# A change to a kernel

A Trainium2 kernel in raw Bass. Each change is traced through the code before it is run; then its result is given, and at the end why.

## The inputs

From the reference program:

~~~python
D_MODEL = 1024
BATCH = 1
SEQ = 512
DEPTH = 2
HEAD_DIM_ATTN = 64
N_HEADS_SB = 8
N_HEADS_DIL = 8
WIDTH_SB = N_HEADS_SB * HEAD_DIM_ATTN
WIDTH_DIL = N_HEADS_DIL * HEAD_DIM_ATTN
ATTN_WIDTH = WIDTH_SB + WIDTH_DIL
DIL_CONFIGS = ((128, 1), (512, 4), (2048, 16))
Q_BLOCK = 128
NUM_BUCKETS = 32
MAX_DISTANCE = 2048
N_HEADS_MLSTM = 8
HEAD_DIM_MLSTM = D_MODEL // N_HEADS_MLSTM
MLSTM_WIDTH = N_HEADS_MLSTM * HEAD_DIM_MLSTM
MLSTM_CHUNK = 128
CONV_WIDTH = 4
FORGET_BIAS_LO = 3.0
FORGET_BIAS_HI = 6.0
D_FF = 2816
N_EVEN = (DEPTH + 1) // 2
N_ODD = DEPTH // 2
EPS = 1e-6
RMS_EPS = 1e-6
LN_EPS = 1e-5
MIX_WIDTH = D_MODEL
POOL_WIDTH = MIX_WIDTH // 2
POOL_WINDOWS = (2, 4, 8, 16)
POOL_GROUPS = len(POOL_WINDOWS)
POOL_GROUP_DIM = POOL_WIDTH // POOL_GROUPS
SSM_WIDTH = MIX_WIDTH - POOL_WIDTH
SSM_GROUP_DIM = 16
SSM_GROUPS = SSM_WIDTH // SSM_GROUP_DIM
SSM_STATE = 64
DT_MIN = 0.001
DT_MAX = 0.1
CONV_CHANNELS = D_MODEL
CONV_KERNEL = 31
N_EVEN_2 = (DEPTH + 1) // 2
def setup_inputs(seed=0):
    out = dict(first_inputs(seed))
    for name, value in second_inputs(seed + 1).items():
        if name != "x":
            out[name + "_2"] = value
    return out
def setup_inputs(seed=0):
    import zlib
    import numpy as np
    out = dict(_drawn_inputs(seed))
    spreads = {}
    factors = {'mlstm_head_g': 21.919,
     'even_norm_2': 3.741,
     'pool_scale_2': 7.115,
     'ssm_log_dt_2': 41.688,
     'ssm_a_re_2': 64.0,
     'ssm_a_im_2': 37.752,
     'ssm_b_re_2': 55.376,
     'ssm_b_im_2': 50.432,
     'ssm_c_re_2': 54.648,
     'ssm_c_im_2': 51.72,
     'odd_norm_2': 4.361,
     'conv_b_2': 22.722,
     'conv_ln_g_2': 18.569,
     'conv_ln_b_2': 51.012}
    for name, (base, spread) in spreads.items():
        noise = np.random.default_rng([zlib.crc32(name.encode()), seed]).standard_normal(out[name].shape)
        drawn = base * np.exp(spread * noise) if base else spread * noise
        out[name] = jnp.asarray(drawn.astype(out[name].dtype))
    for name, factor in factors.items():
        out[name] = (out[name] * factor).astype(out[name].dtype)
    return out
~~~

## The kernel

This version passes the check below. Parts that the changes do not touch are left out, as marked.

~~~python
from contextlib import ExitStack
import numpy as np
import concourse.bass as bass
from concourse import mybir
F32 = mybir.dt.float32
F32R = mybir.dt.float32r
ALU = mybir.AluOpType
ACT = mybir.ActivationFunctionType
AX = mybir.AxisListType
P = 128
T = 512
D = 1024
KD = D // P
# ... lines 14 to 30 left out
CH = 2 * 16
NCH = T // STEP
# ... lines 33 to 39 left out
for _name, _kinds in (("ffn0", "f"), ("attn", "a"), ("ffn1", "f"), ("ffn2", "f"), ("mlstm", "m"),
                      ("ffn3", "f"), ("even", "e"), ("odd", "o")):
    SECTIONS += {
        "f": [(_name + ".gu", 2 * KF), (_name + ".dn", len(DN) * KD)],
        "a": [("attn.qk", 16), ("attn.v", 8), ("attn.out", 8)],
        "m": [("mlstm.qk", 16), ("mlstm.v", 8), ("mlstm.o", 8), ("mlstm.out", 8)],
        "e": [("even.in", 16), ("even.glu", 4), ("even.out", 8)],
        "o": [("odd.in", 24), ("odd.out", 8)],
    }[_kinds]
BLK, TILE = {}, {}
_b = _t = 0
for _name, _n in SECTIONS:
    BLK[_name], TILE[_name] = _b, _t
    _b += _n
    _t += KD if _name.endswith(("dn", "glu")) else _n
NBLK = dict(SECTIONS)
BLOCKS = _b
SPLIT = {}
_c = 0
for _name, _n in (("ffn0", 8), ("attn", 8), ("ffn1", 8), ("ffn2", 8), ("mlstm", 8), ("ffn3", 8), ("even", 8),
                  ("glu", 4), ("even.y", 8), ("odd", 8), ("odd.y", 8), ("final", 8)):
    SPLIT[_name] = _c
    _c += _n
TNO = {}
_c = 0
for _name, _n in SPLIT.items():
    TNO[_name] = _c
    _c += 0 if _name.startswith("ffn") or _name in ("attn", "mlstm", "even") else 4 if _name == "glu" else 8
DEFERRED = ("ffn0", "attn", "ffn1", "ffn2", "mlstm", "ffn3", "even")
X_HIGH = {_name: KD * _i for _i, _name in enumerate(DEFERRED)}
POSTS = ["ffn0", "attn", "ffn1", "ffn2", "mlstm", "ffn3"]
FOLLOWS = {"ffn0": "attn", "attn": "ffn1", "ffn1": "ffn2", "ffn2": "mlstm", "mlstm": "ffn3", "ffn3": "even"}
EVENT = {"ffn0.pre": 0, "odd.pre": 2 * len(POSTS) + 1, "odd.ln": 2 * len(POSTS) + 2, "final": 2 * len(POSTS) + 3}
# ... lines 73 to 81 stand in the diff
                  ("ssm_d", 4), ("conv_b", 8), ("ln_g", 8), ("ln_b", 8), ("head_g", 8), ("conv_w", 31 * 8),
                  ("tap_w", 64), ("mconv_w", 4 * 16), ("log_dt", 16), ("a_re", 16), ("a_im", 16), ("b_i", 1), ("b_f", 1)):
    VEC[_name] = _c
    _c += _n
NVEC = _c
GCOL = {"ffn0.pre": 0, "ffn0.post": 8, "attn.pre": 16, "attn.post": 24, "ffn1.pre": 32, "ffn1.post": 40,
        "ffn2.pre": 48, "ffn2.post": 56, "mlstm.pre": 64, "mlstm.post": 72, "ffn3.pre": 80, "ffn3.post": 88,
        "even.pre": VEC["even_norm"], "odd.pre": VEC["odd_norm"], "final": VEC["final_norm"]}
C_ID, C_TRI, C_ONE, C_INV = 0, P, 2 * P, 3 * P
C_STACK = C_INV + 64
NCONST = C_STACK + ROWS_TAP
ODD, _of = [], {"v": 0, "g": 0, "z": 0}
for _kind in "vgvgvgvgzvgvgzvgvgzzzzzz":
    ODD.append((_kind, _of[_kind]))
    _of[_kind] += 1
GATE_AT = {c: b for b, (kind, c) in enumerate(ODD) if kind == "g"}
def skewed(scratch):
    w = HEADS * STRIP_W
    return bass.AP(tensor=scratch.tensor, offset=scratch.offset + w + P - 1,
                   ap=[[w - 1, P], [STRIP_W, HEADS], [1, T]])
def build(nc, x_in, weights, vecs, consts, rel_bias, buckets, w_gates, pool_w, bst, cst, scratch, turn, park, out):
    ctx = ExitStack()
    with ctx:
        def sem(name):
            return ctx.enter_context(nc.semaphore(name))
        def chunks(ap, n=None):
            return ap.rearrange("p (a n) -> p a n", n=n or T)
# ... lines 109 to 123 left out
        hf_f = place("hf", HF, 4096)
        hf = chunks(hf_f[:, :])
# ... lines 126 to 147 left out
        sg = hf[:, 0:2, :]
        ht = hf[:, 2:4, :]
# ... lines 150 to 161 left out
        x_sq, root, rate_post, rate_pre, both = (cols[:, 4 * j:4 * j + 4] for j in range(5))
# ... lines 163 to 187 left out
        banks = ctx.enter_context(nc.psum_tensor("banks", [P, 8, T], F32))
        lin = [banks[:, i, :] for i in range(4)]
# ... lines 190 to 192 left out
        cols_summed = sem("cols_summed")
# ... lines 194 to 205 left out
        blocks_done = sem("blocks_done")
        tiles_freed = sem("tiles_freed")
# ... lines 208 to 211 left out
        acc_ready = sem("acc_ready")
        branch_sq = sem("branch_sq")
# ... lines 214 to 331 left out
        FREE0 = 4
        def g_of(name, c):
            col = GCOL[name] + c
            return vec[:, col:col + 1]
        def high_part(act, name, s, k=0):
            if isinstance(k, int) and BLK[name] + k + s + AHEAD >= BLOCKS:
                return
            slot = (s + AHEAD) % RING
            act.wait_ge(w_loaded[slot], 16 * (BLK[name] // RING + (s + AHEAD) // RING + 1) + 4 * k)
            act.activation(wh[:, slot, :], raw[:, slot, :], ACT.Copy).then_inc(w_hi, 1)
        def low_part(pool, name, s, k=0):
            if isinstance(k, int) and BLK[name] + k + s + AHEAD >= BLOCKS:
                return
            slot = (s + AHEAD) % RING
            pool.wait_ge(w_hi, BLK[name] + s + AHEAD + 1 + k)
            pool.tensor_tensor(wl[:, slot, :], raw[:, slot, :], wh_f[:, slot, :],
                               ALU.subtract).then_inc(w_split, 1)
        def first_high(act, b):
            act.wait_ge(w_loaded[b], 16)
            act.activation(wh[:, b, :], raw[:, b, :], ACT.Copy).then_inc(w_hi, 1)
# ... lines 352 to 361 left out
        def split_high(act, key, section=None, chunks_=range(KD)):
            for c in chunks_:
                act.wait_ge(t_ready, TNO[key] + c + 1)
                act.activation(xh[:, c, :], hf[:, c, :], ACT.Copy).then_inc(hi_ready, 1)
                if c == 4 and section:
                    high_part(act, section, 0)
        def split_low(pool, key, section=None, chunks_=range(KD)):
            for c in chunks_:
                pool.wait_ge(hi_ready, SPLIT[key] + c + 1)
                if c == 3 and key in DEFERRED[1:]:
                    pool.wait_ge(cols_summed, EVENT[key + ".pre"] + 1)
                pool.tensor_tensor(xl[:, c, :], hf[:, c, :], xh_f[:, c, :], ALU.subtract).then_inc(xn_ready, 1)
                if c == 4 and section:
                    low_part(pool, section, 0)
# ... lines 376 to 391 left out
        def strip_scalar(act):
            act.wait_ge(prep_pe, 1)
            act.activation(lines[0:HEADS, :].rearrange("p (a n) -> p a n", a=2),
                           banks[0:HEADS, 4:6, 0:320], ACT.Copy).then_inc(prep_act, 1)
# ... lines 396 to 404 left out
        def rates_scalar(act):
# ... lines 406 to 408 left out
            act.activation(col(SI), col(PHI), ACT.Sin, scale=TWO_PI).then_inc(prep_act, 1)
            act.activation(col(S2), col(PHI), ACT.Sin, scale=TWO_PI / 2).then_inc(prep_act, 1)
# ... lines 411 to 416 left out
        def prep_vector(dve):
# ... lines 418 to 421 left out
            dve.memset(negones[:, :], -1.0).then_inc(tiles_freed, FREE0)
# ... lines 423 to 471 left out
        def evac(eng, name, n, fn):
            with eng.Fori(0, n // 4) as i:
                for m in range(4):
                    high_part(eng, name, m, 4 * i)
                    eng.wait_ge(blocks_done, BLK[name] + m + 1 + 4 * i)
# ... lines 477 to 504 left out
        def values_out(act, half):
            act.wait_ge(blocks_done, BLK["attn.v"] + 4 * half + 4)
            act.wait_ge(tiles_freed, FREE0 + TILE["attn.v"] + 4 * half)
            for t in range(4):
                act.activation((va, vd)[half][:, t, :], banks[:, 4 + t, :], ACT.Copy,
                               scale=rate_pre[:, t:t + 1]).then_inc(tiles_freed, 1)
        def attention_in_scalar(act):
            for c in range(16):
                if c:
                    high_part(act, "attn.qk", c % 4, c - c % 4)
                if c == 4:
                    act.wait_ge(mask_loaded, 16)
                    act.wait_ge(xn_ready, SPLIT["attn"] + 8)
                    act.activation(ident_r, ident, ACT.Copy).then_inc(mask_turned, 1)
                    act.activation(later_r, later_mask, ACT.Copy).then_inc(mask_turned, 1)
# ... lines 520 to 522 left out
        def attention_in_vector(dve):
            dve.wait_ge(spread, EVENT["attn.pre"] + 1)
            link(dve, dve.tensor_copy(rstd[:, :], banks[:, 6, :]))
            for c in range(16):
                dve.wait_ge(blocks_done, BLK["attn.qk"] + c + 1)
# ... lines 528 to 553 left out
        def attention_tensor(pe, value_tiles, out_chunks):
# ... lines 555 to 574 left out
            def logits_and_scores(u):
                if u == 0:
                    pe.wait_ge(tiles_freed, FREE0 + TILE["attn.v"])
# ... lines 578 to 641 left out
            for u in range(UNITS + 2):
# ... lines 643 to 658 left out
                if u < UNITS:
                    suffix_sums(u, (1, 2, 3))
                    if u == 0:
                        pe.wait_ge(tiles_freed, FREE0 + TILE["attn.v"] + 8)
# ... lines 663 to 665 left out
        def attention_scalar(act):
# ... lines 667 to 688 left out
            def copy_turned(u, j):
# ... lines 690 to 693 left out
                act.activation(pT[u % 2][:, 0:qb + 1, P * qb:P * (qb + 1)],
                               banks[:, TURN_BANK[j], 0:P * (qb + 1)].rearrange("p (a n) -> p a n", n=P),
                               ACT.Copy).then_inc(a_tc, 1)
            def high_of(signal, bank, pair):
                act.wait_ge(signal, 2 * pair + 2)
                act.activation(xh[:, pair + 4 * (bank - 6), :], banks[:, bank, :], ACT.Copy).then_inc(a_oh, 1)
# ... lines 700 to 807 left out
        cbuf = [hf[:, j, :] for j in range(2)]
# ... lines 809 to 813 left out
        fac = [hf[:, 4 + e, :] for e in range(2)]
# ... lines 815 to 845 left out
        def mlstm_tensor(pe, memory_out):
# ... lines 847 to 885 left out
            pe.wait_ge(tiles_freed, FREE0 + TILE["mlstm.o"] + 8)
# ... lines 887 to 905 left out
        def mlstm_scalar(act):
            act.wait_ge(xn_ready, SPLIT["mlstm"] + 8)
            act.wait_ge(gates_loaded, 32)
            act.activation(gates_hi, vec[:, 0:GATES * KD], ACT.Copy, scale=0.0).then_inc(gates_high, 1)
            act.wait_ge(gates_high, 1)
            given = wg[:, :].rearrange("p (k g c) -> p g k c", k=KD, g=2)
            for g in range(2):
                last = act.activation(both_gates(gates_hi)[g], given[:, g], ACT.Copy)
            last.then_inc(gates_high, 1)
            def gate_step(n):
                if n == 0:
# ... lines 917 to 919 left out
                    act.activation(e_row, e_row, ACT.Exp, scale=-1.0).then_inc(g_act, 1)
# ... lines 921 to 923 left out
                elif n == 2:
                    act.wait_ge(g_vec, 2)
                    act.activation(e_row, e_row, ACT.Exp, scale=-1.0).then_inc(g_act, 1)
            def conv_out(i):
                for m in range(4):
# ... lines 929 to 933 left out
                    act.wait_ge(tiles_freed, FREE0 + TILE["mlstm.qk"] + 4 * i + m + 1)
# ... lines 935 to 938 left out
            for half in range(2):
# ... lines 940 to 943 left out
                act.wait_ge(blocks_done, BLK["mlstm.v"] + 4 * half + 4)
                for t in (3, 0, 1, 2):
                    act.activation(mv[:, t, T * half:T * (half + 1)], banks[:, V_BANKS[t] if half else t, :],
                                   ACT.Copy, scale=rate_pre[:, t:t + 1]).then_inc(tiles_freed, 1)
            def decays(u):
                act.wait_ge(m_dm, u + 1)
                act.activation(dm[u % 3], dm[u % 3], ACT.Exp, scale=-1.0).then_inc(m_d, 1)
# ... lines 951 to 956 left out
            def square_of(u):
# ... lines 958 to 960 left out
                act.activation(num_sq[u % 2], banks[:, 4 + u % 2, :], ACT.Square).then_inc(m_sqr, 1)
# ... lines 962 to 964 left out
            def high_of(u):
                act.wait_ge(m_fin, u + 1)
                act.activation(xh[:, u, :], fac[u % 2], ACT.Copy).then_inc(m_hh, 1)
# ... lines 968 to 978 left out
        SCALED_O = POSTS.index("mlstm")
        def mlstm_vector(dve):
# ... lines 981 to 987 left out
            dve.wait_ge(spread, EVENT["mlstm.pre"] + 1)
            link(dve.tensor_copy(rstd[:, :], banks[:, 6, :]))
            with dve.Fori(0, 4) as i:
                for m in range(4):
                    dve.wait_ge(blocks_done, BLK["mlstm.qk"] + 4 * i + m + 1)
# ... lines 993 to 1019 left out
            def scale_o(b):
                dve.wait_ge(blocks_done, BLK["mlstm.o"] + b + 1)
# ... lines 1022 to 1135 left out
        def by_tile(buf, n=NCH):
# ... lines 1137 to 1141 left out
        def gains_vector(dve):
# ... lines 1143 to 1150 left out
            def times(dst, u, v):
                link(tt(col(TA), u[0], v[0], ALU.mult))
                link(tt(col(TB), u[1], v[1], ALU.mult))
                link(tt(dst[0], col(TA), col(TB), ALU.subtract))
                link(tt(col(TA), u[0], v[1], ALU.mult))
                link(tt(col(TB), u[1], v[0], ALU.mult))
                link(tt(dst[1], col(TA), col(TB), ALU.add))
# ... lines 1158 to 1227 left out
        def piece_scalar(act, i):
            one, two = piece_pair(i)
            act.wait_ge(piece_made, i + 1)
            if i < 4:
                act.activation(one, one, ACT.Sin, scale=TWO_PI)
                act.activation(two, two, ACT.Sin, scale=TWO_PI).then_inc(piece_sin, 1)
# ... lines 1234 to 1236 left out
        def parked_piece(sp, kind, q, dst, signal):
            sp.dma_start(dst.rearrange("p (b n) -> p b n", n=T),
                         park[4 * kind:4 * kind + 4, :, T * q:T * (q + 1)].rearrange("b p n -> p b n")
                         ).then_inc(signal, 16)
        def tables_back(sp):
            for slot in range(3):
                sp.wait_ge(piece_out[slot], 64)
            for q, dst in enumerate((sin_f, cos_f)):
                parked_piece(sp, 0, q, dst, tables_in)
# ... lines 1246 to 1253 left out
        def even_in_tensor(pe, first_three):
            name = "even.in"
            def dense(m):
                pe.wait_ge(w_split, BLK[name] + m + 1)
                if m >= 4:
                    pe.wait_ge(tiles_freed, FREE0 + TILE[name] + m - 3)
# ... lines 1260 to 1276 left out
            def kernels():
                for n in range(NSTATE_T):
                    if n % 8 == 0:
                        pe.wait_ge(s_state, 3 + n // 8)
                    dst = banks[0:CH, 4 + n // 4, NCH * (n % 4):NCH * (n % 4 + 1)]
                    for q in range(2):
                        b0 = b_raw[q][:, CH * n:CH * (n + 1)]
                        pe.matmul(dst[:, 0:CH], b0, c_raw[q][:, CH * n:CH * (n + 1)], start=(q == 0), stop=(q == 1),
                                  skip_group_check=True)
                    for q in range(2):
                        b0 = b_raw[q][:, CH * n:CH * (n + 1)]
                        last = pe.matmul(dst[:, CH:NCH], b0, tile_of(lag_f[q], n)[:, 0:NCH - CH], start=(q == 0),
# ... lines 1289 to 1291 left out
            def outputs(b):
                for j in range(4):
                    n = 4 * b + j
                    dst = banks[:, 4 + b, NCH * j:NCH * (j + 1)]
                    pe.matmul(dst, tile_of(toep_f, n), tile_of(ut_f, n), start=True, stop=False,
                              skip_group_check=True)
                    for q in range(2):
                        last = pe.matmul(dst[:, 1:NCH], tile_of(lag_f[q], n), tile_of(state[q], n)[:, 0:NCH - 1],
# ... lines 1300 to 1302 left out
            spread_rate(pe, EVENT["even.pre"], rate_pre, 6)
# ... lines 1304 to 1333 left out
        def even_tensor(pe):
# ... lines 1335 to 1341 left out
            pe.wait_ge(tiles_freed, FREE0 + TILE["even.glu"])
            for b in range(2):
                pe.wait_ge(w_split, BLK["even.glu"] + b + 1)
# ... lines 1345 to 1350 left out
            for b in range(2):
# ... lines 1352 to 1356 left out
                last.then_inc(blocks_done, 1)
            for b in range(2, 4):
                pe.wait_ge(w_split, BLK["even.glu"] + b + 1)
                pe.wait_ge(tiles_freed, FREE0 + TILE["even.glu"] + 2 * b - 2)
# ... lines 1361 to 1364 left out
                last.then_inc(blocks_done, 1)
        def even_scalar(act):
# ... lines 1367 to 1369 left out
            for m in range(16):
# ... lines 1371 to 1374 left out
                act.wait_ge(blocks_done, BLK["even.in"] + m + 1)
                if m < 4:
                    act.wait_ge(e_scaled, m + 2)
                    act.activation(uin[:, m, :].rearrange("p (s c) -> p c s", s=STEP),
                                   lin[m].rearrange("p (c s) -> p c s", s=STEP), ACT.Copy).then_inc(tiles_freed, 1)
                else:
                    act.activation(uz[:, m, :], lin[m % 4], ACT.Copy).then_inc(tiles_freed, 1)
                if m in (4, 5):
                    for g in range(4 * m - 16, 4 * m - 12):
                        half, q, r = g // 4, g // 2 % 2, g % 2
                        act.wait_ge(b_turned, g + 1)
                        act.activation(lag_f[q][:, T * (2 * half + r):T * (2 * half + r + 1)],
                                       banks[:, 4 + 2 * q + r, :], ACT.Copy).then_inc(b_taken, 1)
                if m == 11:
                    for g in range(4):
                        act.wait_ge(k_made, g + 1)
                        act.activation(toep_f[0:CH, T * g:T * (g + 1)], banks[0:CH, 4 + g, :],
                                       ACT.Copy).then_inc(k_taken, 1)
# ... lines 1393 to 1396 left out
                if m == 12:
                    for b in range(4):
                        act.wait_ge(y_made, b + 1)
                        act.activation(ut_f[:, T * b:T * (b + 1)], banks[:, 4 + b, :], ACT.Copy).then_inc(y_taken, 1)
# ... lines 1401 to 1404 left out
            for c in range(4):
                act.wait_ge(t_ready, TNO["glu"] + c + 1)
                act.activation(y_hi[:, c, :], uin[:, c, :], ACT.Copy).then_inc(hi_ready, 1)
            gate(6)
            gate(7)
            for b in range(4):
                high_part(act, "even.glu", b)
                if b >= 2:
                    act.wait_ge(tiles_freed, FREE0 + TILE["even.glu"] + 2 * b - 2)
                act.wait_ge(blocks_done, BLK["even.glu"] + b + 1)
# ... lines 1415 to 1419 left out
        def squares_between(act, n, section):
            act.activation(unused(), inv_d, ACT.Sqrt)
            for c in range(KD + 1):
                if c:
                    act.wait_ge(tiles_freed, FREE0 + TILE[section] + c)
                    act.activation(hf[:, c - 1, :], x[:, c - 1, :], ACT.Square).then_inc(x_squared, 1)
                if c < KD:
                    high_part(act, section, c % 4, c - c % 4)
        def residual(dve, name, nxt):
            for c in range(KD + 1):
                if c < KD:
                    dve.wait_ge(blocks_done, BLK[name] + c + 1)
# ... lines 1432 to 1434 left out
        def add_square(dve, name, c):
            dve.wait_ge(x_squared, 8 * {"ffn0.pre": 0, "odd.pre": 1, "final": 2}[name] + c + 1)
            if c > 1:
                dve.wait_ge(acc_ready, ADDED[name] + c - 1)
            buf = gauge0 if name == "ffn0.pre" else hf
            dve.tensor_tensor(acc[:, :], buf[:, 0, :] if c == 1 else acc[:, :], buf[:, c, :],
                              ALU.add).then_inc(acc_ready, 1)
        def even_vector(dve):
            ts, tt, stt = dve.tensor_scalar, dve.tensor_tensor, dve.scalar_tensor_tensor
            dve.wait_ge(spread, EVENT["even.pre"] + 1)
            dve.tensor_copy(acc[:, :], banks[:, 6, :]).then_inc(e_scaled, 1)
            dve.wait_ge(e_scaled, 1)
            for m in range(4):
                dve.wait_ge(blocks_done, BLK["even.in"] + m + 1)
# ... lines 1449 to 1489 left out
            for g, w in enumerate((2, 4, 8, 16)):
                u_g = uin[:, 4 + g, :]
                src, k = u_g, 1
                while k < w:
                    dst = win[steps % 2]
                    dve.tensor_copy(dst[:, 0:k], src[:, 0:k])
                    tt(dst[:, k:T], src[:, k:T], src[:, 0:T - k], ALU.add).then_inc(e_win, 1)
                    steps += 1
                    dve.wait_ge(e_win, steps)
                    src, k = dst, 2 * k
# ... lines 1500 to 1509 left out
            for g in range(4):
# ... lines 1511 to 1513 left out
                stt(hf[:, g, :], banks[:, 4 + g % 2, :], vec[:, c0:c0 + 1], zin[:, g, :],
                    ALU.mult, ALU.mult).then_inc(t_ready, 1)
            for b in range(4):
                dve.wait_ge(e_sig, b + 1)
                tt(hf[:, 4 + b, :].rearrange("p (c s) -> p c s", s=STEP),
                   lin[2 * (b % 2)].rearrange("p (s c) -> p c s", s=STEP),
                   sig_e[b % 2].rearrange("p (s c) -> p c s", s=STEP), ALU.mult).then_inc(tiles_freed, 2)
                dve.wait_ge(tiles_freed, FREE0 + TILE["even.glu"] + 2 * b + 2)
                dve.wait_ge(e_gate, 5 + b)
                tt(hf[:, 4 + b, :], hf[:, 4 + b, :], zin[:, 4 + b, :], ALU.mult).then_inc(t_ready, 1)
            residual(dve, "even.out", "odd.pre")
        def even_load(pool):
            for dst, src in ((b_raw[0], bst[0]), (b_raw[1], bst[1]), (c_raw[0], cst[0]), (c_raw[1], cst[1])):
                pool.dma_start(dst, src).then_inc(e_loaded, 16)
            pool.iota(iota_t, [[STEP, NCH]], base=0, channel_multiplier=0,
                      allow_small_or_imprecise_dtypes=True).then_inc(iota_ready, 1)
        def even_pool(pool):
# ... lines 1531 to 1537 left out
            def rated(m):
                pool.wait_ge(tiles_freed, FREE0 + TILE["even.in"] + m + 1)
# ... lines 1540 to 1555 left out
        def turn_u(sp):
            for b in range(4):
                sp.wait_ge(tiles_freed, FREE0 + TILE["even.in"] + b + 1)
# ... lines 1559 to 1598 left out
        def odd_in_tensor(pe, first_three):
# ... lines 1600 to 1611 left out
            first_three("odd.in", "odd")
            for b in range(3, len(ODD)):
# ... lines 1614 to 1616 left out
                pe.wait_ge(w_split, BLK["odd.in"] + b + 1)
                if b >= 4:
                    pe.wait_ge(tiles_freed, FREE0 + TILE["odd.in"] + b - 3)
# ... lines 1620 to 1623 left out
        def odd_tensor(pe):
            event = EVENT["odd.ln"]
            for c in range(0, KD, 2):
                pe.wait_ge(o_pair, c // 2 + 1)
                mm = col_sum(pe, wide_sums[1], gpad[:, c, 0:T], c == 0, c == KD - 2)
            mm.then_inc(cols_summed, 1)
            spread_rate(pe, event, rate_post, 7)
        def odd_scalar(act):
            act.wait_ge(o_v, 1)
            def tap_products(c):
# ... lines 1634 to 1636 left out
                for j in range(TAPS_POOL):
                    tap = CONV_K - TAPS_POOL + j
                    act.activation(taps[c % 2][j], gpad[:, c, tap:tap + T], ACT.Copy,
                                   scale=conv_weight(c, tap)).then_inc(tap_prod, 1)
# ... lines 1641 to 1647 left out
            for b, (kind, c) in enumerate(ODD):
                if b == GATE_AT[KD - 1] + 4:
                    keep_pe_sum(KD - 1)
                if b:
                    high_part(act, "odd.in", b % 4, b - b % 4)
# ... lines 1653 to 1657 left out
                if b == len(ODD) - 1:
                    for other in range(KD):
                        act.wait_ge(o_cen, other + 1)
                        act.activation(gpad[:, other, 0:T], cc[:, other, :], ACT.Square).then_inc(squares, 1)
                act.wait_ge(blocks_done, BLK["odd.in"] + b + 1)
                if kind == "g":
                    act.activation(gpad[:, c, PAD:PAD + T], lin[(b - 1) % 4], ACT.Copy)
# ... lines 1665 to 1668 left out
            act.wait_ge(cols_summed, EVENT["odd.ln"] + 1)
            act.activation(root, sums[1], ACT.Sqrt, bias=eps[:, 1:2]).then_inc(root_ready, 1)
            act.activation(unused(), inv_d, ACT.Silu)
            for c in range(KD + 1):
# ... lines 1673 to 1676 left out
                if c:
                    act.wait_ge(t_ready, TNO["odd.y"] + c)
                    act.activation(xh[:, c - 1, :], hf[:, c - 1, :], ACT.Copy).then_inc(hi_ready, 1)
            squares_between(act, 1, "odd.out")
        def odd_vector(dve):
# ... lines 1682 to 1716 left out
            event = EVENT["odd.ln"]
            rate_vector(dve, event, rate_post)
            dve.wait_ge(spread, event + 1)
            for c in range(KD + 1):
                if c < KD:
                    b = VEC["ln_g"] + c
                    dve.wait_ge(squares, c + 1)
                    stt(cc[:, c, :], cc[:, c, :], vec[:, b:b + 1], banks[:, 7, :], ALU.mult, ALU.mult).then_inc(o_n, 1)
                if c:
                    dve.wait_ge(o_s, c)
                    tt(hf[:, c - 1, :], cc[:, c - 1, :], zz[:, c - 1, :], ALU.mult).then_inc(t_ready, 1)
            residual(dve, "odd.out", "final")
        TOTAL_BANK = (6, 5, 4)
        wide_sums = [banks[:, bank, :] for bank in TOTAL_BANK]
        sums = [w[:, 0:T:P] for w in wide_sums]
        S0, SG, SP = (8, 15), (9, 14), (10, 13)
        TOTAL = (12, 11, 7)
        def col_sum(pe, dst, chunk, first, last):
            for s in range(4):
                mm = pe.matmul(dst[:, P * s:P * (s + 1)], chunk[:, P * s:P * (s + 1)], inv_d.to_broadcast([P, P]),
                               start=(first and s == 0), stop=last, skip_group_check=True)
            return mm
        def spread_columns(pe, dst, rate):
            for s in range(4):
                last = pe.transpose(dst[:, P * s:P * (s + 1)], rate[:, s:s + 1].to_broadcast([P, P]), ident)
            return last
        def spread_rate(pe, event, rate, bank):
            pe.wait_ge(rate_ready, event + 1)
            spread_columns(pe, banks[:, bank, :], rate).then_inc(spread, 1)
        def branch_tensor(pe, name):
# ... lines 1747 to 1763 stand in the diff
            pe.wait_ge(acc_ready, ADDED[name] + (7 if whole else 6))
            mm = col_sum(pe, wide_sums[0], acc, True, whole)
            if not whole:
                pe.wait_ge(x_squared, 16 if name == "odd.pre" else 24)
                mm = col_sum(pe, wide_sums[0], hf[:, KD - 1, :], False, True)
            mm.then_inc(cols_summed, 1)
        def root_scalar(act, event, src):
            act.activation(root, src, ACT.Sqrt, bias=eps[:, 0:1]).then_inc(root_ready, 1)
        def rate_vector(dve, event, rate):
            dve.wait_ge(root_ready, event + 1)
            dve.reciprocal(rate, root).then_inc(rate_ready, 1)
        def product3(pe, dst, q, t, in_hi, in_lo, first, last):
            cols = slice(t * P, (t + 1) * P)
            pe.matmul(dst, wh[:, q, cols], in_hi, start=first, stop=False)
            pe.matmul(dst, wl[:, q, cols], in_hi, start=False, stop=False)
            return pe.matmul(dst, wh[:, q, cols], in_lo, start=False, stop=last)
        def block_mm(pe, dst, q, hi, lo, n=KD, k0=0, total=KD):
            for k in range(n):
                last = product3(pe, dst, q, k, hi[:, k0 + k, :], lo[:, k0 + k, :], k0 + k == 0,
                                k0 + k == total - 1)
            last.then_inc(blocks_done, 1)
        block = ctx.enter_context(nc.Block())
        @block.sync
        def _(sp):
            sp.dma_start(vec[:, :], vecs).then_inc(in_loaded, 16)
            def load(i, s):
# ... lines 1790 to 1797 left out
            def loads(lo, hi):
                if hi // RING > lo // RING:
                    with sp.Fori(lo // RING, hi // RING) as i:
                        for s in range(RING):
                            sp.wait_ge(blocks_done, 4 * i + s - 3)
                            load(i, s)
            def some(blocks):
                for b in blocks:
                    sp.wait_ge(blocks_done, b - 3)
                    load(b // RING, b % RING)
            first = BLK["even.in"]
# ... lines 1809 to 1817 left out
            loads(first + 16, BLK["odd.in"])
            for b in range(len(ODD)):
                some([BLK["odd.in"] + b])
# ... lines 1821 to 1824 left out
            loads(BLK["odd.out"], BLOCKS)
            for c in range(KD):
                sp.wait_ge(t_ready, TNO["final"] + c + 1)
                sp.dma_start(out[:, c, :], hf[:, c, :]).then_inc(out_done, 16)
            sp.wait_ge(out_done, 16 * KD)
        @block.tensor
        def _(pe):
            def three_high(name, k, first):
                tile = slice(k * P, (k + 1) * P)
                for s in range(3):
                    if first:
                        pe.wait_ge(w_split, BLK[name] + s + 1)
# ... lines 1837 to 1842 left out
            def three_last(ks):
                for s in range(3):
                    for k in ks:
                        last = product3(pe, lin[s], s, k, xh[:, k, :], xl[:, k, :], False, k == ks[-1])
                    last.then_inc(blocks_done, 1)
            def two_begun(name, key):
                pe.wait_ge(tiles_freed, FREE0 + TILE["even.glu"] + 6)
                for s in range(2):
                    pe.wait_ge(w_split, BLK[name] + s + 1)
# ... lines 1852 to 1856 left out
            def third_joins(name):
                pe.wait_ge(w_split, BLK[name] + 3)
                for k in range(4):
                    product3(pe, lin[2], 2, k, xh[:, k, :], xl[:, k, :], k == 0, False)
            def first_three(name, key):
# ... lines 1862 to 1864 left out
                pe.wait_ge(tiles_freed, FREE0 + TILE[name])
# ... lines 1866 to 1893 left out
            def linear(name, key=None, amid=None, begun=False):
# ... lines 1895 to 1898 left out
                if key or begun:
                    pe.wait_ge(w_split, BLK[name] + 4)
                    block_mm(pe, lin[3], 3, xh, xl)
                with pe.Fori(1 if key or begun else 0, NBLK[name] // 4) as i:
                    for s in range(4):
                        pe.wait_ge(w_split, BLK[name] + s + 1 + 4 * i)
                        pe.wait_ge(tiles_freed, FREE0 + TILE[name] + 4 * i + s - 3)
                        block_mm(pe, lin[s], s, xh, xl)
            def token_major(name, half, dst, freed):
                for b in range(4):
                    pe.wait_ge(w_split, BLK[name] + 4 * half + b + 1)
                    for kk in range(2):
                        k = 2 * b + kk
                        cols = slice(kk * T, (kk + 1) * T)
                        for t in range(4):
                            if k == 0:
                                pe.wait_ge(tiles_freed, FREE0 + TILE[name] + freed[t])
                            tok = slice(t * P, (t + 1) * P)
                            pe.matmul(dst[t], xh[:, k, tok], wh[:, b, cols], start=(k == 0), stop=False)
                            pe.matmul(dst[t], xh[:, k, tok], wl[:, b, cols], start=False, stop=False)
                            last = pe.matmul(dst[t], xl[:, k, tok], wh[:, b, cols], start=False,
                                             stop=(k == 7))
                    last.then_inc(blocks_done, 1)
# ... lines 1922 to 1924 left out
            def ffn(name, idx):
                gu, dn_ = name + ".gu", name + ".dn"
# ... lines 1927 to 1929 left out
                if idx == 0:
                    pe.wait_ge(consts_loaded, 16)
                    square_tensor(pe, "ffn0.pre")
                spread_rate(pe, EVENT[name + ".pre"], rate_pre, 6)
                pe.wait_ge(w_split, BLK[gu] + 4)
                block_mm(pe, lin[3], 3, xh, xl)
                with pe.Fori(1, KF // 2) as i:
                    for s in range(4):
                        pe.wait_ge(w_split, BLK[gu] + s + 1 + 4 * i)
                        if s % 2 == 0:
                            pe.wait_ge(tiles_freed, FREE0 + TILE[gu] + 4 * i + s - 2)
                        block_mm(pe, lin[s], s, xh, xl)
                pe.wait_ge(h_lo, 2 + KF * idx + DN[0] + DN[1])
                with pe.Fori(0, 2) as i:
                    for m in range(4):
                        pe.wait_ge(tiles_freed, FREE0 + TILE[dn_] + 4 * i + m - 3)
                        k0 = 0
                        for j, n in enumerate(DN):
                            pe.wait_ge(w_split, BLK[dn_] + 3 * m + j + 1 + 12 * i)
# ... lines 1949 to 1953 left out
            ffn("ffn0", 0)
            linear("attn.qk", "attn", lambda pe: spread_rate(pe, EVENT["attn.pre"], rate_pre, 6))
            attention_tensor(pe, attention_values, attention_out)
            pe.wait_ge(tiles_freed, FREE0 + TILE["attn.out"])
# ... lines 1958 to 1963 left out
            ffn("ffn1", 1)
            ffn("ffn2", 2)
            linear("mlstm.qk", "mlstm", lambda pe: spread_rate(pe, EVENT["mlstm.pre"], rate_pre, 6))
# ... lines 1967 to 1969 left out
            for b in range(8):
                pe.wait_ge(w_split, BLK["mlstm.o"] + b + 1)
                pe.wait_ge(tiles_freed, FREE0 + TILE["mlstm.o"] + (b - 3 if b > 2 else -4))
                block_mm(pe, lin[b % 4], b % 4, xh, xl)
                if b == 0:
                    pe.wait_ge(tiles_freed, FREE0 + TILE["mlstm.o"])
# ... lines 1976 to 1981 left out
            ffn("ffn3", 3)
            even_in_tensor(pe, first_three)
            even_tensor(pe)
            linear("even.out", "even.y")
            square_tensor(pe, "odd.pre")
            spread_rate(pe, EVENT["odd.pre"], rate_post, 7)
            odd_in_tensor(pe, first_three)
            odd_tensor(pe)
            linear("odd.out", "odd.y")
            square_tensor(pe, "final")
            spread_rate(pe, EVENT["final"], rate_post, 7)
        @block.scalar
        def _(act):
            def branch_out(name):
                p = POSTS.index(name)
                per = NBLK[name + ".dn" if name.startswith("ffn") else name + ".out"] // KD
                section = name + (".dn" if per > 1 else ".out")
                buf = gauge if per > 1 else gauge_mix
                act.activation(unused(), inv_d, ACT.Sqrt)
                if p == 0:
                    act.wait_ge(halved, 4)
                for m in range(KD):
                    last = m == KD - 1
                    for j in range(per):
                        b = per * m + j
                        high_part(act, section, b % 4, b - b % 4)
                    act.wait_ge(blocks_done, BLK[section] + per * (m + 1))
                    if m >= 2:
                        act.wait_ge(acc_ready, ADDED[name] + 3 * max(1, m - 2))
                    g = g_of(name + ".post", m)
                    act.activation(buf[:, S0[m % 2], :], lin[m % 4], ACT.Square).then_inc(branch_sq, 1)
                    act.activation(buf[:, SG[m % 2], :], lin[m % 4], ACT.Square, scale=g).then_inc(branch_sq, 1)
                    if last:
                        act.wait_ge(cols_summed, EVENT[name + ".post"] + 1)
                        root_scalar(act, EVENT[name + ".post"], sums[0])
                    act.activation(hf[:, m, :], lin[m % 4], ACT.Copy, scale=g).then_inc(branch_sq, 1)
                    if name == "ffn3":
                        for i in PIECES[m - 1] if m else PIECES_AHEAD:
                            piece_scalar(act, i)
                        if m == 3:
                            act.activation(unused(), inv_d, ACT.Sqrt)
            def split_x(name):
                event = EVENT[name + ".pre"]
                for c in range(KD):
                    if event and c == KD - 1:
                        act.wait_ge(cols_summed, event + 1)
                    if name == "ffn0":
                        act.wait_ge(x_loaded[c], 16)
                        if c == 0:
                            act.wait_ge(in_loaded, 16)
                    else:
                        act.wait_ge(x_ready, 8 * (event // 2 - 1) + c + 1)
                    g = g_of(name + ".pre", c)
                    act.activation(xh[:, c, :], x[:, c, :], ACT.Copy, scale=g).then_inc(x_high, 1)
                    act.activation(hf[:, c, :], x[:, c, :], ACT.Copy, scale=g).then_inc(hi_ready, 1)
                    if name == "ffn0" and c < 3:
                        first_high(act, c)
                    if c == 4:
                        high_part(act, name + {"attn": ".qk", "mlstm": ".qk", "even": ".in"}.get(name, ".gu"), 0)
                        if event:
                            act.wait_ge(fresh_ready, event // 2 + 1)
                            root_scalar(act, event, x_sq)
            def ffn(name, idx):
                gu = name + ".gu"
                def silu(i, s):
                    act.wait_ge(gate_scaled, KF * idx + 2 * i + s + 1)
                    act.activation(sg[:, s, :], sg[:, s, :], ACT.Silu).then_inc(gate_act, 1)
                def hidden_high(i, s):
                    act.wait_ge(h_mul, KF * idx + 2 * i + s + 3)
                    act.activation(at(hh, 2 * i + s), ht[:, s, :], ACT.Copy).then_inc(h_hi, 1)
                if idx == 0:
                    for c in range(KD):
                        act.activation(gauge0[:, c, :], x[:, c, :], ACT.Square).then_inc(x_squared, 1)
# ... lines 2055 to 2083 left out
            act.wait_ge(tiles_freed, FREE0)
            act.activation(unused(), inv_d, ACT.Copy)
            split_x("ffn0")
            ffn("ffn0", 0)
# ... lines 2088 to 2092 left out
            ffn("ffn1", 1)
            split_x("ffn2")
            ffn("ffn2", 2)
# ... lines 2096 to 2099 left out
            ffn("ffn3", 3)
            for slot in range(3):
                act.wait_ge(piece_out[slot], 64)
            split_x("even")
            even_scalar(act)
            act.wait_ge(cols_summed, EVENT["odd.pre"] + 1)
            root_scalar(act, EVENT["odd.pre"], sums[0])
            split_high(act, "odd", "odd.in")
            odd_scalar(act)
            act.wait_ge(cols_summed, EVENT["final"] + 1)
            root_scalar(act, EVENT["final"], sums[0])
        @block.vector
        def _(dve):
            def whole(name, n):
                rate_vector(dve, EVENT[name], rate_post)
                dve.wait_ge(spread, EVENT[name] + 1)
                for c in range(KD):
                    dve.scalar_tensor_tensor(hf[:, c, :], x[:, c, :], g_of(name, c), banks[:, 7, :],
                                             ALU.mult, ALU.mult).then_inc(t_ready, 1)
            def post(name):
                p = POSTS.index(name)
                ffn_ = name.startswith("ffn")
                per = 3 if ffn_ else 1
                section = name + (".dn" if ffn_ else ".out")
                buf = gauge if ffn_ else gauge_mix
                event = EVENT[name + ".post"]
                for m in range(KD):
# ... lines 2127 to 2134 stand in the diff
                        dve.wait_ge(tiles_freed, FREE0 + TILE[section] + m + 1)
                        for w, slots in enumerate((S0, SG, SP)):
# ... lines 2137 to 2144 stand in the diff
                scale_x = 8 * p
                moved_ = scale_x + (KD if p >= SCALED_O else 0)
                def term(c):
                    return (lin[3], banks[:, 6, :])[c % 2]
                def move(c):
                    if c >= 2:
                        dve.wait_ge(x_ready, scale_x + c - 1)
                    dve.tensor_tensor(term(c), hf[:, c, :], banks[:, 7, :], ALU.mult).then_inc(scaled, 1)
                def add(c):
                    dve.wait_ge(scaled, moved_ + c + 1)
                    dve.tensor_tensor(x[:, c, :], x[:, c, :], term(c), ALU.add).then_inc(x_ready, 1)
                def next_stat():
                    dve.wait_ge(rate_ready, event + 1)
                    dve.wait_ge(cols_summed, event + 2)
                    link(dve, dve.tensor_tensor(both, sums[1], rate_post, ALU.mult))
                    link(dve, dve.scalar_tensor_tensor(sums[2], sums[2], 2.0, both, ALU.mult, ALU.add))
                    link(dve, dve.tensor_tensor(sums[2], sums[2], rate_post, ALU.mult))
# ... lines 2162 to 2168 stand in the diff
                add(1)
                move(2)
                for c in range(2, KD):
                    if c + 1 < KD:
                        move(c + 1)
                    add(c)
                    if c == 2:
                        next_stat()
                rate_vector(dve, event + 1, rate_pre)
            def ffn(name, idx):
                gu = name + ".gu"
                event = EVENT[name + ".pre"]
                if idx == 0:
                    for c in range(1, KD):
                        add_square(dve, "ffn0.pre", c)
                    dve.wait_ge(cols_summed, 1)
                    dve.tensor_copy(x_sq, sums[0]).then_inc(fresh_ready, 1)
                    rate_vector(dve, 0, rate_pre)
                    credits_vector(dve)
                dve.wait_ge(spread, event + 1)
                link(dve, dve.tensor_copy(rstd[:, :], banks[:, 6, :]))
                with dve.Fori(0, KF // 2) as i:
                    for s in range(2):
                        n = 2 * i + (KF * idx + s)
                        dve.wait_ge(blocks_done, BLK[gu] + 4 * i + 2 * s + 1)
                        dve.wait_ge(h_mul, n + 1)
                        dve.tensor_tensor(sg[:, s, :], lin[2 * s], rstd[:, :], ALU.mult).then_inc(gate_scaled, 1)
                        dve.wait_ge(blocks_done, BLK[gu] + 4 * i + 2 * s + 2)
# ... lines 2197 to 2199 left out
                        dve.wait_ge(tiles_freed, FREE0 + TILE[gu] + 4 * i + 2 * s + 2)
# ... lines 2201 to 2210 left out
                post(name)
# ... lines 2212 to 2216 left out
            ffn("ffn0", 0)
            attention_in_vector(dve)
            attention_vector(dve)
            post("attn")
            ffn("ffn1", 1)
            ffn("ffn2", 2)
            mlstm_vector(dve)
            post("mlstm")
            ffn("ffn3", 3)
            even_vector(dve)
            whole("odd.pre", 1)
            odd_vector(dve)
            whole("final", 2)
        @block.gpsimd
        def _(pool):
            def ffn(name, idx):
# ... lines 2233 to 2240 left out
                split_low(pool, name, section=gu)
# ... lines 2242 to 2251 left out
                low_parts(pool, name + ".dn")
            ffn("ffn0", 0)
            pool.wait_ge(blocks_done, BLK["attn.qk"])
# ... lines 2255 to 2259 left out
            ffn("ffn1", 1)
            ffn("ffn2", 2)
# ... lines 2262 to 2265 left out
            ffn("ffn3", 3)
            split_low(pool, "even", "even.in")
            even_pool(pool)
            split_low(pool, "odd", "odd.in")
            pool.wait_ge(xn_ready, SPLIT["odd"] + KD)
            def gated(b, c):
                pool.wait_ge(tiles_freed, FREE0 + TILE["odd.in"] + b + 1)
# ... lines 2273 to 2300 left out
            for b, (kind, c) in enumerate(ODD):
# ... lines 2302 to 2305 left out
                if b:
                    low_part(pool, "odd.in", b % 4, b - b % 4)
# ... lines 2308 to 2319 left out
            split_low(pool, "odd.y")
            for s in range(NBLK["odd.out"]):
                low_part(pool, "odd.out", s % 4, s - s % 4)
# ... lines 2323 to 2345 left out
def kernel(**inputs):
# ... lines 2347 to 2356 left out
    def ffn(layer, j):
# ... lines 2358 to 2364 left out
    ffn(0, 0)
# ... lines 2366 to 2371 left out
    ffn(0, 1)
    ffn(1, 0)
# ... lines 2374 to 2380 left out
    ffn(1, 1)
# ... lines 2382 to 2434 left out
~~~

## The check

Each version is built for the chip and then run in the instruction-level simulator with its race detector on. The run must end, and the outputs must be finite and agree with the reference within bounds. A version can fail by a data race, a semaphore race, a deadlock, NaN or inf, wrong values, a read of memory that it has not written, or a refusal by the build. The simulator fills memory that was never written with NaN and refuses most reads of bytes that still belong to an earlier tile.

## Change 1, to the kernel above

~~~diff
--- before.py
+++ after.py
@@ -73,9 +73,10 @@
 for _i, _name in enumerate(POSTS):
     EVENT[_name + ".post"] = 2 * _i + 1
     EVENT[FOLLOWS[_name] + ".pre"] = 2 * _i + 2
-ADDED = {"ffn0.pre": 0, "odd.pre": 7 + 18 * len(POSTS), "final": 13 + 18 * len(POSTS)}
+SUMS = 3 * (KD - 2) + 2
+ADDED = {"ffn0.pre": 0, "odd.pre": 7 + SUMS * len(POSTS), "final": 13 + SUMS * len(POSTS)}
 for _i, _name in enumerate(POSTS):
-    ADDED[_name] = 7 + 18 * _i
+    ADDED[_name] = 7 + SUMS * _i
 VEC = {}
 _c = 0
 for _name, _n in (("norm_g", 96), ("even_norm", 8), ("odd_norm", 8), ("final_norm", 8), ("pool_scale", 4),
@@ -1747,17 +1748,15 @@
             p = POSTS.index(name)
             buf = gauge if name.startswith("ffn") else gauge_mix
             event = EVENT[name + ".post"]
-            pe.wait_ge(acc_ready, ADDED[name] + 18)
+            pe.wait_ge(acc_ready, ADDED[name] + SUMS - 4)
             col_sum(pe, wide_sums[0], buf[:, TOTAL[0], :], True, False)
             pe.wait_ge(branch_sq, 24 * p + 22)
             col_sum(pe, wide_sums[0], buf[:, S0[1], :], False, True).then_inc(cols_summed, 1)
-            col_sum(pe, wide_sums[1], buf[:, TOTAL[1], :], True, False)
             spread_rate(pe, event, rate_post, 7)
-            col_sum(pe, wide_sums[2], buf[:, TOTAL[2], :], True, False)
-            pe.wait_ge(branch_sq, 24 * p + 23)
-            col_sum(pe, wide_sums[1], buf[:, SG[1], :], False, True)
-            pe.wait_ge(tiles_freed, FREE0 + TILE[name + (".dn" if name.startswith("ffn") else ".out")] + KD)
-            col_sum(pe, wide_sums[2], buf[:, SP[1], :], False, True).then_inc(cols_summed, 1)
+            pe.wait_ge(acc_ready, ADDED[name] + SUMS - 1)
+            col_sum(pe, wide_sums[2], buf[:, TOTAL[2], :], True, True)
+            pe.wait_ge(acc_ready, ADDED[name] + SUMS)
+            col_sum(pe, wide_sums[1], buf[:, TOTAL[1], :], True, True).then_inc(cols_summed, 1)
         def square_tensor(pe, name):
             event = EVENT[name]
             whole = name == "ffn0.pre"
@@ -2127,8 +2126,9 @@
                     if m >= 2:
                         dve.wait_ge(acc_ready, ADDED[name] + 3 * max(1, m - 2))
                     if m == KD - 1:
-                        rate_vector(dve, event, rate_post)
-                    dve.wait_ge(branch_sq, 24 * p + 3 * m + 3)
+                        dve.wait_ge(blocks_done, BLK[section] + per * KD)
+                    else:
+                        dve.wait_ge(branch_sq, 24 * p + 3 * m + 3)
                     dve.scalar_tensor_tensor(buf[:, SP[m % 2], :], lin[m % 4], g_of(name + ".post", m), x[:, m, :],
                                              ALU.mult, ALU.mult).then_inc(tiles_freed, 1)
                     if 1 <= m < KD - 1:
@@ -2137,8 +2137,17 @@
                             if m > 1:
                                 dve.wait_ge(acc_ready, ADDED[name] + 3 * (m - 2) + w + 1)
                             kept = banks[:, TOTAL_BANK[w], :]
-                            dve.tensor_tensor(buf[:, TOTAL[w], :] if m == KD - 2 else kept, buf[:, slots[m % 2], :],
+                            dve.tensor_tensor(buf[:, TOTAL[w], :] if m == KD - 2 and w == 0 else kept, buf[:, slots[m % 2], :],
                                               buf[:, slots[0], :] if m == 1 else kept, ALU.add).then_inc(acc_ready, 1)
+                    if m == KD - 1:
+                        dve.wait_ge(tiles_freed, FREE0 + TILE[section] + KD)
+                        dve.wait_ge(acc_ready, ADDED[name] + SUMS - 2)
+                        dve.tensor_tensor(buf[:, TOTAL[2], :], buf[:, SP[1], :], banks[:, TOTAL_BANK[2], :],
+                                          ALU.add).then_inc(acc_ready, 1)
+                        dve.wait_ge(branch_sq, 24 * p + 3 * m + 2)
+                        dve.tensor_tensor(buf[:, TOTAL[1], :], buf[:, SG[1], :], banks[:, TOTAL_BANK[1], :],
+                                          ALU.add).then_inc(acc_ready, 1)
+                        rate_vector(dve, event, rate_post)
                     if name == "ffn3":
                         for i in PIECES[m]:
                             piece_vector(dve, i)
@@ -2162,7 +2171,7 @@
                     link(dve, dve.tensor_tensor(x_sq, sums[2], x_sq, ALU.add))
                     dve.tensor_scalar(x_sq, x_sq, 0.0, None, ALU.max).then_inc(fresh_ready, 1)
                 dve.wait_ge(spread, event + 1)
-                dve.wait_ge(tiles_freed, FREE0 + TILE[section] + KD)
+                dve.wait_ge(branch_sq, 24 * p + 24)
                 move(0)
                 add(0)
                 move(1)
~~~

### Trace

1. The hunks in order.
- Hunk 1: `SUMS = 3 * (KD - 2) + 2` = 20 replaces 18 in `ADDED`. It touches every `acc_ready` value.
- Hunk 2, `branch_tensor`: the first wait becomes `ADDED + 16`. Banks 5 and 4 now get one `col_sum` group each, from `TOTAL[2]` = slot 7 and `TOTAL[1]` = slot 11, behind `acc_ready` +19 and +20. The `branch_sq` 23 and `tiles_freed` waits are removed.
- Hunk 3, `post` at m = 7: `rate_vector` moves down, and the product waits on `blocks_done` instead of `branch_sq` 24p+24.
- Hunk 4: at m = 6 only w = 0 goes to SBUF (slot 12). Two new adds at m = 7 read banks 4 and 5 and write slots 7 and 11.
- Hunk 5: the wait before `move(0)` becomes `branch_sq` 24p+24.

2. Counts of `acc_ready`. The add for (m, w) brings it to ADDED + 3(m-1) + w + 1: +1..3 at m = 1, +7..9 at m = 3, +16, 17, 18 at m = 6. The new adds give +19 and +20, which equals `SUMS`. For ffn0, ADDED is 7 and the branch ends at 27 = `ADDED["attn"]`. ffn3 starts at 107 and ends at 127 = `ADDED["odd.pre"]`. The odd square adds 6, giving 133 = 13 + 120. One engine increments the semaphore, and the totals agree.

3. PE's first wait, `ADDED + SUMS - 4` = +16, is the m = 6, w = 0 add, which writes slot 12 and is the last VectorE read of bank 6. The following `col_sum(pe, wide_sums[0], buf[:, TOTAL[0], :], True, False)` writes bank 6 while VectorE may still add in place in banks 5 and 4. These are different banks, and the slot 12 data is complete at +16. `branch_sq` 24p+22 covers `S0[1]` of m = 7.

4. Banks 4 and 5. The slot 7 add waits for `tiles_freed` at TILE+KD, raised by the m = 7 product that writes `SP[1]` = slot 13, and for +18, the last write of bank 4. The bank 5 write at +17 is covered by the same wait. The slot 11 add waits for `branch_sq` 24p + 21 + 2 = 24p+23, the `SG[1]` Square. Each add has one PSUM input and one SBUF input, which VectorE allows. PE overwrites bank 4 after +19 and bank 5 after +20, each with `start` on s = 0. The later three column blocks find their bits cleared and overwrite. The sums then cover m = 0..7 once each, so the values hold.

5. Removed waits and deadlock. The PE wait on `tiles_freed` is implied by +19, and `branch_sq` 23 by +20. The cycle test runs as follows. PE needs +16 and `branch_sq` 22, then raises `cols_summed`. ScalarE takes the root and raises `root_ready`. VectorE reaches `rate_vector` after its two adds, which need only `branch_sq` 23, issued before ScalarE's `cols_summed` wait. PE's `spread_rate` then gets `rate_ready`, and +19 and +20 are already met. No wait depends on a later instruction of its own chain.

6. `move(0)` writes `lin[3]` and reads `hf[:, 0, :]`. ScalarE's last read of `lin[3]` is the `hf[:, 7, :]` Copy, which raises 24p+24, the new wait. VectorE's own m = 7 read of `lin[3]` was waited on through `tiles_freed` in step 4. `move(1)` writes bank 6 after `spread`, which follows `rate_ready`, `root_ready` and the Sqrt that read `sums[0]`. Both writes are ordered.

7. The m = 7 product, first its output. It writes slot 13, last read by the m = 5, w = 2 add at +15. The wait `ADDED + 3 * max(1, m - 2)` is +15 at m = 7, which closes it.

8. The m = 7 product, its PSUM input. It reads `lin[m % 4]` = bank 3 after `dve.wait_ge(blocks_done, BLK[section] + per * KD)`, so the matmul writes are complete. For ffn0, per = 3 and the value is BLK["ffn0.dn"] + 24. ScalarE waits `act.wait_ge(blocks_done, BLK[section] + per * (m + 1))`, the same value at m = 7, plus `acc_ready` +15, which VectorE also holds. It then issues two Squares reading `lin[3]`.
Does anything keep the two readers of bank 3 apart? Before the change, `branch_sq` 24p+24 placed the product after all three ScalarE reads. For m = 0..6 the wait 24p+3m+3 still does so. At m = 7 the latest `branch_sq` value VectorE has waited on is 24p+21, from m = 6, and the 24p+23 wait comes after the product. ScalarE waits on nothing VectorE raises at m = 7 before its Squares. Both engines are released by the same PE increment and read all 512 columns of bank 3 on 128 partitions.
The Trainium skill, page "PSUM — Partial Sum Buffer", states that two engines on one bank and quadrant at once raise `PSUM_COLLISION`, a ScalarE read against a VectorE read included, and that colliding readers mostly get wrong data. This is an unordered pair on one bank, first in `post("ffn0")`.

9. The third ScalarE read, the `hf[:, 7, :]` Copy, follows `cols_summed` at event+1. That needs only +16 and `branch_sq` 22 on PE, neither of which follows the m = 7 product. This pair on bank 3 is unordered too.

10. An early `tiles_freed`. The increment to TILE+KD used to imply that ScalarE had finished with `lin[3]` and had written `hf[:, 7, :]`. It now implies neither. `first_three` waits `tiles_freed` at `TILE[name]`, but `three_last` writes `lin[0..2]`, and in `ffn` the `block_mm(pe, lin[3], 3, xh, xl)` follows `spread_rate` of the next norm, which follows `x_ready` and hence 24p+24. The bodies of `three_high` and `first_three` are partly left out.

11. The root buffer. ScalarE's post Sqrt writes `root` after `cols_summed` event+1, and VectorE's reciprocal reads it after `root_ready` event+1. The next `root_scalar(act, event, x_sq)` waits on `fresh_ready`, raised in `next_stat` after `rate_ready`, so the move of `rate_vector` leaves `root` ordered.

12. Weighing. Counts, accumulation groups, the wait chain and the SBUF slots close in steps 2 to 7, and no space grows. What remains is bank 3 at m = 7: VectorE's product and ScalarE's two Squares have no order on any schedule and start from the same `blocks_done` value, with the Copy of step 9 as a second, later pair. No byte of the bank is written in that window, so a detector that looked only at bytes could let it through. The check counts bank conflicts as races, and the expected first failure is a PSUM bank conflict on bank 3 at the end of ffn0.

Verdict before the run: it fails with a data race (chance of passing: 30 in 100).

### Result

The version failed with a data race.

~~~text
PsumBankConflict: PSUM bank conflict (core 0): Activation READ(banks) and the earlier DVE READ(banks) both use PSUM bank 3, partitions 0-31, and nothing orders them: the earlier instruction is DVE instruction #165 and engine Activation is only synchronized with DVE instructions through #160.
Prior Instruction I-9499 : DVE TensorScalarPtr wait:S[blocks_done]>=68 out=[dt.float32@xs_sb_52_set+6656:[[8192, 128], [1, 512]]] in=[dt.float32@banks_set+1536:[[4096, 128], [1, 512]], dt.float32@vecs_sb_61_set+15:[[592, 128], [1, 1]], dt.float32@x_sb_49_set+3584:[[4096, 128], [1, 512]]] op0=AluOpType.mult reverse0=False op1=AluOpType.mult reverse1=False apply_transpose=False is_tensor_scalar_addr=False is_scalar_tensor_tensor=True is_tensor_tensor_scan=False negate_second_output=False  update:S[tiles_freed]++1
Current Instruction I-7414 : ACT Activation wait:S[acc_ready]>=22 out=[dt.float32@xs_sb_52_set+7680:[[8192, 128], [1, 512]]] in=[dt.float32@banks_set+1536:[[4096, 128], [1, 512]], 0, 1, 0] func=ActivationFunctionType.Square  update:S[branch_sq]++1
~~~

## Trying a fix

Step 8 found it; step 9 adds the Copy. `blocks_done>=68` is the DVE product's wait, `acc_ready>=22` (7 + 15) the Activation Square's; both read `banks_set+1536`, bank 3. Every ScalarE read must precede the product, and the Copy must precede the root wait.

~~~diff
--- before.py
+++ after.py
@@ -2011,8 +2011,8 @@
                     act.activation(buf[:, S0[m % 2], :], lin[m % 4], ACT.Square).then_inc(branch_sq, 1)
                     act.activation(buf[:, SG[m % 2], :], lin[m % 4], ACT.Square, scale=g).then_inc(branch_sq, 1)
+                    act.activation(hf[:, m, :], lin[m % 4], ACT.Copy, scale=g).then_inc(branch_sq, 1)
                     if last:
                         act.wait_ge(cols_summed, EVENT[name + ".post"] + 1)
                         root_scalar(act, EVENT[name + ".post"], sums[0])
-                    act.activation(hf[:, m, :], lin[m % 4], ACT.Copy, scale=g).then_inc(branch_sq, 1)
                     if name == "ffn3":
                         for i in PIECES[m - 1] if m else PIECES_AHEAD:
@@ -2126,8 +2126,5 @@
                     if m >= 2:
                         dve.wait_ge(acc_ready, ADDED[name] + 3 * max(1, m - 2))
-                    if m == KD - 1:
-                        dve.wait_ge(blocks_done, BLK[section] + per * KD)
-                    else:
-                        dve.wait_ge(branch_sq, 24 * p + 3 * m + 3)
+                    dve.wait_ge(branch_sq, 24 * p + 3 * m + 3)
                     dve.scalar_tensor_tensor(buf[:, SP[m % 2], :], lin[m % 4], g_of(name + ".post", m), x[:, m, :],
                                              ALU.mult, ALU.mult).then_inc(tiles_freed, 1)
~~~

The product waits for 24p+24, after all three ScalarE reads of bank 3. The Copy no longer waits for PE, so the product and both adds can still precede the root, and `tiles_freed` again covers the Copy. No count changes, and PE's `branch_sq` 22 still names the first Square. The new risk is an earlier write of `hf[:, 7, :]`, whose former users are partly left out; chunks 0 to 6 are already written without that wait, so it is small. Chance of passing: 88 in 100.

The patched version passed the check.

The pass bears out the missing order and cures it: 24p+24 now follows all three ScalarE reads. It gives up the product's start on `blocks_done`, and the root queues behind the Copy. "Every ScalarE read must precede the product, and the Copy must precede the root wait" is too strong: the Copy could stay after the root wait with the product on 24p+24, or the product could wait for 24p+23, after both Squares, and the Copy for the product's `tiles_freed`. "The Copy no longer waits for PE" holds only for `cols_summed`: it still follows ScalarE's wait on `blocks_done`. Neither hunk was tested alone, and the patched version was not run on a chip.

## Why change 1 failed

The rule stands in the message and in the Trainium skill, "PSUM — Partial Sum Buffer": two engines may not use one bank and quadrant at once, reads included. By that page a chip raises `PSUM_COLLISION`, and the reads mostly return wrong data, when they overlap (not run). In the original kernel the wait on `branch_sq` 24p+24 put the product after all three ScalarE reads.

The trace in hindsight. Step 8 decided it, and its pair is the one that the message names. Step 1 is wrong in two places: the code pairs bank 4 with slot 7 at +19 and bank 5 with slot 11 at +20, as step 4 has it, and `ADDED` for "ffn0.pre" and "ffn0" stays 0 and 7, so not every `acc_ready` value moves. The result settles the doubt of step 12: the detector reports two reads of one bank although no byte is written.

The second pair, the product against the Copy in step 9, was not reached by the failing run; the patched version orders it too. Step 10 rested partly on left-out lines of `three_high` and `first_three`, but its link from `spread_rate` back to 24p+24 can be read in the printed code: `spread_rate` waits for `rate_ready`, which `rate_vector(dve, event + 1, rate_pre)` raises at the end of `post`, after the wait on 24p+24. The runs do not test that link alone, and in the patched version `tiles_freed` at TILE+KD again implies the Copy.

To carry over. When a wait that stands before a PSUM access is removed, moved or replaced, list every TensorE, ScalarE and VectorE access to that bank and check that each pair from two different engines on the same quadrant is still ordered, in either direction, reads against reads included.
